# A change to a kernel

A Trainium2 kernel in raw Bass. Each change is traced through the code before it is run; then its result is given, and at the end why.

## The inputs

From the reference program:

~~~python
D_MODEL = 1024
BATCH = 1
SEQ = 256
DEPTH = 2
CHUNK = 64
Q_BLOCK = 128
N_GROUPS = 4
GROUP_WIDTH = D_MODEL // N_GROUPS
D_MIX = N_GROUPS * GROUP_WIDTH
HEAD_DIM = 64
N_HEADS_G = GROUP_WIDTH // HEAD_DIM
DIFF_D = HEAD_DIM // 2
Q_LORA = 256
KV_LORA = 128
QK_NOPE = 64
QK_ROPE = 32
V_HEAD = HEAD_DIM
ROPE_THETA = 10000.0
IDX_HEADS = 8
IDX_DIM = 32
TOPK_MAX = 256
BAND_CHUNKS = 8
REL_CLIP = 128
D_FF = 2816
N_EXPERTS = 8
TOP_K = 2
D_FF_EXPERT = 3584
N_DENSE = (DEPTH + 1) // 2
N_MOE = DEPTH // 2
EPS = 1e-6
IN_LAYOUT = (
    ('a_q', N_HEADS_G * 2 * DIFF_D), ('a_k', N_HEADS_G * 2 * DIFF_D), ('a_v', N_HEADS_G * 2 * DIFF_D),
    ('b_qd', Q_LORA), ('b_kvd', KV_LORA), ('b_kr', QK_ROPE),
    ('c_q', GROUP_WIDTH), ('c_k', GROUP_WIDTH), ('c_v', GROUP_WIDTH),
    ('c_qi', IDX_HEADS * IDX_DIM), ('c_ki', IDX_DIM), ('c_wi', IDX_HEADS),
    ('d_q', GROUP_WIDTH), ('d_k', GROUP_WIDTH), ('d_v', GROUP_WIDTH),
)
DEPTH_2 = 1
N_HEADS_NA = 8
GRID_W = 64
def setup_inputs(seed=0):
    out = dict(first_inputs(seed))
    for name, value in second_inputs(seed + 1).items():
        if name != "x":
            out[name + "_2"] = value
    return out
def setup_inputs(seed=0):
    import zlib
    import numpy as np
    out = dict(_drawn_inputs(seed))
    spreads = {}
    factors = {'mla_q_norm_g': 8.0, 'band_rel_bias': 2.978, 'ffn2_post_g_2': 3.524}
    for name, (base, spread) in spreads.items():
        noise = np.random.default_rng([zlib.crc32(name.encode()), seed]).standard_normal(out[name].shape)
        drawn = base * np.exp(spread * noise) if base else spread * noise
        out[name] = jnp.asarray(drawn.astype(out[name].dtype))
    for name, factor in factors.items():
        out[name] = (out[name] * factor).astype(out[name].dtype)
    return out
~~~

## The kernel

This version passes the check below. Parts that the changes do not touch are left out, as marked.

~~~python
import math
from contextlib import ExitStack
import concourse.bass as bass
import numpy as np
from concourse import mybir
F32 = mybir.dt.float32
F32R = mybir.dt.float32r
BF16 = mybir.dt.bfloat16
I32 = mybir.dt.int32
ALU = mybir.AluOpType
ACT = mybir.ActivationFunctionType
AX_X = mybir.AxisListType.X
P = 128
T = 256
NB = T // P
D = 1024
KT = D // P
CHW = 2048
RING = 6
PIECE = CHW // 2
SPLITS = 4
ADA_RING = 2
LAYERS = 2
D_IN, D_IN_PAD = 3016, 3072
FW = 256
FF_STEPS = 2816 // FW
EX_STEPS = 3584 // FW
EXPERTS = 8
EPS = 1e-6
MASK = -1e30
TAKEN = -3.0e38
N_SEL = 64
HD = 64
A_Q, A_K, A_V, B_QD, B_KVD, B_KR = 0, 256, 512, 768, 1024, 1152
C_Q, C_K, C_V, C_QI, C_KI, C_WI, D_Q, D_K, D_V = 1184, 1440, 1696, 1952, 2208, 2240, 2248, 2504, 2760
B_UQ = B_QD
B_UKV = A_Q
C_WORK = B_QD + P
C_KIREP = B_QD
GEMM_GROUPS = [6, 2, 6, 2, 6, 2]
FF_CHUNKS, EX_CHUNKS = 3 * FF_STEPS, 3 * EX_STEPS
# ... lines 42 to 46 left out
MOE_CHUNK = OUT1_CHUNK + 4
FFN1_CHUNK = MOE_CHUNK + EXPERTS * EX_CHUNKS
QKV_CHUNK = FFN1_CHUNK + FF_CHUNKS
OUT2_CHUNK = QKV_CHUNK + 12
FFN2_CHUNK = OUT2_CHUNK + 4
N_CHUNKS = FFN2_CHUNK + FF_CHUNKS
GEMM_CHUNK = [IN0_CHUNK, OUT0_CHUNK, IN1_CHUNK, OUT1_CHUNK, QKV_CHUNK, OUT2_CHUNK]
FFN_CHUNK = [FFN0_CHUNK, FFN1_CHUNK, FFN2_CHUNK]
EX_TOTAL = EXPERTS * EX_CHUNKS
assert EX_CHUNKS % RING == 0 and 2 * RING % SPLITS == 0 and EX_STEPS % 2 == 0
N_WORK = 8448
HTH_AT, HTL_AT = 5120, 5632
ADA_AHEAD = [(0, 0), (0, CHW), (0, 2 * CHW), (1, 0), (1, CHW), (1, 2 * CHW)]
ADA_CHUNKS = LAYERS * 6 * 4
ADA_EARLY = 8
ADA_MID = 26
ADA_IN_B = 5
COL = {}
# ... lines 65 to 69 left out
N_COLS = _at
XG_AT, YE_AT, PS_AT, WS_AT, CT_AT = 2048, 3072, 4096, 4352, 4608
Z_WORDS = 6 * D + ADA_RING * CHW
NA_AT, DIL_AT, TRI_AT, IOTA_AT, RW_AT, LNM_AT, RT_AT = 0, 4096, 8192, 8320, 8448, 8512, 9024
FS_WORDS = 1536
def head_slot(h):
    return (h % 2) * 2 + h // 2
class Group:
    def __init__(self, kind, half, layer, gi):
        self.kind, self.half, self.layer, self.gi = kind, half, layer, gi
        self.units, self.fill0, self.n_fills = [], 0, 0
class Unit:
    def __init__(self, kind, b, part, g, su):
        self.kind, self.b, self.part, self.g, self.layer, self.su = kind, b, part, g, g.layer, su
        self.nk = P * (b + 1) if g.layer < LAYERS else T
        self.bi = self.pu = self.idx = self.comb = None
        self.first_of_group = not g.units
def attention_plan():
    groups, units = [], []
    count = {"su": 0, "bi": 0, "pu": 0, "fill": 0, "idx": 0, "comb": 0}
    def take(name):
        count[name] += 1
        return count[name] - 1
    for layer in range(LAYERS + 1):
        kinds = "ABCD" if layer < LAYERS else ["N0", "N1", "L0", "L1"]
# ... lines 95 to 97 left out
        for g in groups[first:]:
            g.fill0 = count["fill"]
            g.n_fills = {"A": 2, "B": 10, "C": 4, "D": 2, "N": 2, "L": 2}[g.kind]
            count["fill"] += g.n_fills
        for g in groups[first:]:
            todo = {"A": [("A", b, c) for b in range(NB) for c in range(2)],
                    "C": [("I", b, hg) for b in range(NB) for hg in range(2)] + [("C", b, 0) for b in range(NB)]}
            for kind, b, part in todo.get(g.kind, [(g.kind, b, 0) for b in range(NB)]):
# ... lines 106 to 108 left out
                else:
                    u.bi = take("bi")
                    if not (kind == "A" and part == 0):
                        u.pu = take("pu")
                    if kind == "A" and part == 1:
                        u.comb = take("comb")
# ... lines 115 to 117 left out
GROUPS, UNITS = attention_plan()
N_CONST = 8
SPLIT_NO = {t: t if t < 5 else t - 1 for t in range(10) if t != 5}
NORM_NO = {0: 1, 2: 2, 3: 3, 5: 4, 6: 5, 7: 6, 8: 7, 9: 8}
SQUARES = {0: 2, 2: 4, 3: 6, 5: 8, 6: 10, 7: 12, 8: 16, 9: 18}
X_READY = {2: 1, 3: 2, 5: 3, 6: 5, 7: 6, 9: 7}
def release(u):
    if u.kind == "I":
        return "idx", u.idx + 1
    if u.kind == "A" and u.part == 1:
        return "comb", u.comb + 1
    return "pT", (UNITS[u.su + 1] if u.kind == "A" else u).pu + 1
def piece_no(chunk, half=0):
    return 2 * chunk + half
def fill_part(u):
    if u.g.gi + 1 == len(GROUPS) or GROUPS[u.g.gi + 1].layer != u.layer:
        return None
    g, i = GROUPS[u.g.gi + 1], u.g.units.index(u)
    parts = [(0, 4), (4, 6), (6, 8), (8, 10)] if g.kind == "B" else [(0, g.n_fills)]
    return (g, *parts[i]) if i < len(parts) else None
def last_of_group(u):
    return u is u.g.units[-1]
def units_of(layer):
    return [u for u in UNITS if u.layer == layer]
def pu_end(layer):
    return max(u.pu for u in UNITS if u.layer == layer and u.pu is not None) + 1
def stream_turns(eng, n_steps, per_step, first_chunk, body):
    per_turn = RING // per_step
    turns = n_steps // per_turn
    if turns > 1:
        with eng.Fori(0, turns) as turn:
            for s in range(per_turn):
                body(first_chunk + s * per_step, turn, s)
    else:
        turns = 0
    for s in range(turns * per_turn, n_steps):
        body(first_chunk + s * per_step, 0, s)
def program(nc, d):
    with ExitStack() as ctx:
        def sb(name, shape, dt=F32):
            return ctx.enter_context(nc.sbuf_tensor(name, shape, dt))
        def sem(name):
            return ctx.enter_context(nc.semaphore(name))
        arena = sb("arena", [P, N_WORK + NB * D_IN_PAD])
        arena_at = nc.sbuf_base - 4 * (N_WORK + NB * D_IN_PAD)
        def split(name, shape, word):
            return nc.alloc_sbuf_tensor_at(name, [P] + shape, F32R, offset=arena_at + 4 * word)
        WH = split("weights_high", [SPLITS, PIECE], 0)
        WL = split("weights_low", [SPLITS, PIECE], SPLITS * PIECE)
        hTH = split("hT_high", [NB, 2, P], N_WORK + HTH_AT)
        hTL = split("hT_low", [NB, 2, P], N_WORK + HTL_AT)
        XTH = sb("xt_high", [P, KT, T], F32R)
        XTL = sb("xt_low", [P, KT, T], F32R)
        ring = sb("ring", [P, RING, CHW])
        X = sb("X", [P, NB, D])
        XN = sb("XN", [P, NB, D])
        gate_mix = sb("gate_mix", [P, D])
        gate_ffn = sb("gate_ffn", [P, D])
        Z = sb("Z", [P, Z_WORDS])
# ... lines 177 to 179 left out
        FS = sb("FS", [P, FS_WORDS])
# ... lines 181 to 198 left out
        ps = ctx.enter_context(nc.psum_tensor("ps", [P, 8, 512], F32))
        QK = arena[:, 0:4096].rearrange("p (g n) -> p g n", g=2)
        PR = arena[:, 4096:6144].rearrange("p (u s k) -> p u s k", u=2, s=4)
        PT = arena[:, 6144:7168].rearrange("p (h b q) -> p h b q", h=4, b=NB)
        UQ = arena[:, 7168:7936].rearrange("p (k n) -> p k n", k=2)
        UKV = arena[:, 7936:8448]
        proj_words = arena[:, N_WORK:]
        PROJ = proj_words.rearrange("p (b n) -> p b n", b=NB)
        XT = proj_words[:, 0:KT * T].rearrange("p (k n) -> p k n", k=KT)
        YB = proj_words[:, 0:NB * D].rearrange("p (b n) -> p b n", b=NB)
        XG = proj_words[:, XG_AT:XG_AT + D].rearrange("p (k s) -> p k s", k=KT)
        YE = proj_words[:, YE_AT:YE_AT + D]
        PSEL = proj_words[:, PS_AT:PS_AT + T].rearrange("p (b s) -> p b s", b=NB)
        WSEL = proj_words[:, WS_AT:WS_AT + T].rearrange("p (b s) -> p b s", b=NB)
        CT = proj_words[:, CT_AT:CT_AT + T].rearrange("p (b s) -> p b s", b=NB)
# ... lines 214 to 223 left out
        def rt(i, n):
            return Z[:, RT_AT + i:RT_AT + i + n]
# ... lines 226 to 240 left out
        XGH = XTH[:, 0:4, :].rearrange("p a (c s) -> p (a c) s", c=2)
        XGL = XTL[:, 0:4, :].rearrange("p a (c s) -> p (a c) s", c=2)
        hbuf = FS[:, 512:1024].rearrange("p (b n) -> p b n", b=2)
        KB = FS[:, 0:768].rearrange("p (b h n) -> p b h n", b=2, h=4)
        KI4 = FS[:, 0:1024].rearrange("p (h n) -> p h n", h=4)
        SEL = [FS[:, 1280:1408], FS[:, 1024:1280]]
        TR = FS[:, 1280:1536].rearrange("p (i h n) -> p i h n", i=4, h=4)
        junk = FS[:, 1280:1536]
        lam_in = FS[:, 0:256].rearrange("p (l n) -> p l n", l=LAYERS)
        lam_pr = FS[:, 256:384].rearrange("p (l n) -> p l n", l=LAYERS)
        zero = sb("zero", [1, P], BF16)
        finite = unit[0:1, :].bitcast(BF16)
        full = [sem(f"ring_full{i}") for i in range(RING)]
        hi_ready, lo_ready, piece_done = sem("hi_ready"), sem("lo_ready"), sem("piece_done")
# ... lines 255 to 273 left out
        scores, biased, probs, combined, idx_added = (sem(n) for n in ("scores", "biased", "probs", "combined", "idx_added"))
        pT_ps, pT_ready, o_ps, mixed = (sem(n) for n in ("pT_ps", "pT_ready", "o_ps", "mixed"))
        route_ps, route_max, route_exp, route_sel, rank_ps, route_ready = (
            sem(n) for n in ("route_ps", "route_max", "route_exp", "route_sel", "rank_ps", "route_ready"))
        dve_chain, root_in, root_out, half_ready = (sem(n) for n in ("dve_chain", "root_in", "root_out", "half_ready"))
# ... lines 279 to 292 left out
        def chunk_loaded(eng, m, local, turn):
            before = (MOE_CHUNK if m["sweep"] == 0 else 0) + local
            eng.wait_ge(m["full"][(MOE_CHUNK + local) % RING], turn * 16 + 16 * (before // RING + 1))
        def expert_piece(local, half):
            return (ring[:, (MOE_CHUNK + local) % RING, half * PIECE:(half + 1) * PIECE],
                    piece_no(MOE_CHUNK + local, half) % SPLITS)
        block = ctx.enter_context(nc.Block())
        @block.sync
        def _(sp):
            sp.dma_start(X[:, :, :], d["x"].rearrange("a (b p) n -> p (a b) n", p=P)).then_inc(x_in, 16)
            def load_chunks(first, count):
                def load(n, turn, s):
                    sp.wait_ge(lo_ready, turn * (2 * RING) + piece_no(n - RING, 2))
                    src = stream[bass.ds(turn * RING + n, 1)].rearrange("a p n -> (a p) n")
                    sp.dma_start(ring[:, n % RING, :], src).then_inc(full[n % RING], 16)
                stream_turns(sp, count, 1, first, load)
            for n in range(RING):
                if n in (0, 2):
# ... lines 311 to 333 left out
        def _(pool):
            def load_ada(a, turn=0):
                before = a - ADA_RING if a >= ADA_EARLY + ADA_RING else a - ADA_EARLY
                pool.wait_ge(ada_used, turn * ADA_RING + (before + 1))
                src = ada[bass.ds(turn * ADA_RING + a, 1)].rearrange("a p n -> (a p) n")
                pool.dma_start(ada_ring[:, a % ADA_RING, :], src).then_inc(ada_full[a % ADA_RING], 16)
            def load_adas(first, count):
                with pool.Fori(0, count // ADA_RING) as turn:
                    for a in range(first, first + ADA_RING):
                        load_ada(a, turn)
            roots = [0]
            def root(lo, hi):
                roots[0] += 1
                pool.wait_ge(root_in, roots[0])
                pool.tensor_tensor(rstd[:, lo:hi], rstd[:, lo:hi], minus_half[:, lo:hi], ALU.pow).then_inc(root_out, 1)
            def attention_roots():
                root(0, 4)
                for b in range(NB):
                    root(4, 8)
            for a in range(ADA_RING):
                pool.dma_start(ada_ring[:, a, :], ada[a]).then_inc(ada_full[a], 16)
            for i, dst in enumerate(ada_places):
                pool.dma_start(dst, ada[ADA_RING + i]).then_inc(ada_ahead[i], 16)
            pool.memset(minus_half[:, :], -0.5).then_inc(half_ready, 1)
            pool.wait_ge(half_ready, 1)
            load_adas(ADA_EARLY, ADA_RING)
            root(0, 2)
            us = units_of(0)
            for n, u in enumerate(us):
                if n == 0:
                    root(0, 4)
                    for a in range(ADA_EARLY, ADA_EARLY + ADA_IN_B):
                        load_ada(a + ADA_RING)
                a = ADA_EARLY + ADA_IN_B + n
                if a < ADA_MID:
                    load_ada(a + ADA_RING)
                if n >= 1 and us[n - 1].comb is not None:
                    root(4, 8)
            root(0, 2)
            load_adas(ADA_RING + ADA_MID, ADA_CHUNKS - ADA_RING - ADA_MID)
            root(0, 2)
            attention_roots()
            pool.wait_ge(mod_ready, 12)
            pool.dma_start(Z[:, TRI_AT:TRI_AT + 2 * P], d["tri_iota"]).then_inc(late_in, 16)
            pool.dma_start(Z[:, RW_AT:RW_AT + 64], d["router"]).then_inc(late_in, 16)
            pool.dma_start(Z[:, LNM_AT:LNM_AT + 512], d["lnm"]).then_inc(late_in, 16)
            pool.dma_start(Z[:, NA_AT:NA_AT + 4096], d["na"]).then_inc(late_in, 16)
            pool.dma_start(Z[:, DIL_AT:DIL_AT + 4096], d["dil"]).then_inc(late_in, 16)
            root(0, 2)
            pool.dma_start(final_g, d["rows"][4:5, :].broadcast_to([P, D])).then_inc(rows_in, 16)
            pool.dma_start(f1_post_g, d["rows"][5:6, :].broadcast_to([P, D])).then_inc(rows_in, 16)
            pool.wait_ge(x_ready, 8)
            pool.dma_start(gate_mix[:, :], d["rows"][6:7, :].broadcast_to([P, D])).then_inc(rows_in2, 16)
            pool.dma_start(gate_ffn[:, :], d["rows"][7:8, :].broadcast_to([P, D])).then_inc(rows_in2, 16)
            for lo, hi in ((4, 6), (0, 2), (4, 6), (0, 2), (0, 4), (4, 6), (0, 2), (4, 6)):
                root(lo, hi)
        @block.tensor
        def _(pe):
            def mark(s):
                nc.tensor.matmul(ps[0:1, 7, 0:2], zero[:, 0:1], finite[:, 0:2], start=True, stop=True,
                                 skip_group_check=True).then_inc(s, 1)
            def transpose_x(t):
                for j in range(4):
                    for kt in (2 * j, 2 * j + 1):
                        for b in range(NB):
                            m = nc.tensor.transpose(ps[:, j, (kt % 2) * T + b * P:(kt % 2) * T + (b + 1) * P],
                                                    XN[:, b, kt * P:(kt + 1) * P], ident[:, :])
                    m.then_inc(xt_ps, 1)
            def product(out, xh, xl, at, n, last):
                slot, c = at
                wh, wl = WH[:, slot, c:c + 512], WL[:, slot, c:c + 512]
                nc.tensor.matmul(out, xh, wh, start=n, stop=False, skip_group_check=True)
                nc.tensor.matmul(out, xh, wl, start=False, stop=False, skip_group_check=True)
                return nc.tensor.matmul(out, xl, wh, start=False, stop=last, skip_group_check=True)
            def up_piece(chunk, half, turn, banks, pair):
                pe.wait_ge(lo_ready, turn * (2 * RING) + (piece_no(chunk, half) + 1))
                for b in range(NB):
                    for i in range(2):
                        kt = 2 * pair + i
                        xs = slice(b * P, (b + 1) * P)
                        m = product(ps[:, banks[b], :], XTH[:, kt, xs], XTL[:, kt, xs],
                                    (piece_no(chunk, half) % SPLITS, i * 512), kt == 0, kt == KT - 1)
                m.then_inc(piece_done, 1)
            def gemm(g):
                for q in range(GEMM_GROUPS[g]):
                    if q >= 2:
                        pe.wait_ge(gemm_out, 2 * sum(GEMM_GROUPS[:g]) + 2 * (q - 1))
                    banks = [4 + 2 * (q % 2) + b for b in range(NB)]
                    for pair in range(4):
                        up_piece(GEMM_CHUNK[g] + 2 * q + pair // 2, pair % 2, 0, banks, pair)
            def clear_y(banks):
                for j in banks:
                    nc.tensor.matmul(ps[:, j, :], zero[:, :], finite, start=True, stop=False,
                                     skip_group_check=True)
            def ffn(i):
                n0 = FFN_CHUNK[i]
                h0 = FF_STEPS * i
                clear_y(range(4))
                def turn_both():
                    for b in range(NB):
                        for f in range(2):
                            m = nc.tensor.transpose(ps[:, 6 + b, f * P:(f + 1) * P], hbuf[:, b, f * P:(f + 1) * P], ident[:, :])
                    m.then_inc(hT_ps, 1)
                def down_piece(chunk, f, turn, last):
                    pe.wait_ge(lo_ready, turn * (2 * RING) + (piece_no(chunk, f) + 1))
                    for b in range(NB):
                        for half in range(2):
                            m = product(ps[:, 2 * b + half, :], hTH[:, b, f, :], hTL[:, b, f, :],
                                        (piece_no(chunk, f) % SPLITS, half * 512), False, last and f == 1)
                    m.then_inc(piece_done, 1)
                for pair in range(4):
                    up_piece(n0 + pair // 2, pair % 2, 0, (4, 5), pair)
                def step(n, turn, s):
                    k = turn * 2 + (h0 + 1 + s)
                    for pair in range(4):
                        if pair == 0:
                            pe.wait_ge(h_ready, k)
                        up_piece(n + pair // 2, pair % 2, turn, (4, 5), pair)
                        if pair == 0:
                            turn_both()
                    pe.wait_ge(hT_ready, k)
                    for f in range(2):
                        down_piece(n + 2, f, turn, False)
# ... lines 457 to 460 left out
                for f in range(2):
                    down_piece(n0 + FF_CHUNKS - 1, f, 0, True)
            def mod_columns(first, count, fills_before, ada_needed):
                pe.wait_ge(ada_used, ada_needed)
                if fills_before:
                    pe.wait_ge(mod_ready, fills_before)
                for i, m6 in enumerate(range(first, first + count)):
                    for j in range(KT):
                        c = i * KT + j
                        m = nc.tensor.matmul(ps[:, 6, c:c + 1], ada_acc[:, m6, j * P:(j + 1) * P], ones[:, 0:1],
                                             start=True, stop=True)
                m.then_inc(mod_ps, 1)
            def mod_rows(m6, fills_before):
                for half in range(2):
                    pe.wait_ge(mod_ready, fills_before + half)
                    nc.tensor.matmul(ps[:, 6, :], ones[:, :], ada_acc[:, m6, half * 512:(half + 1) * 512],
                                     start=True, stop=True).then_inc(mod_ps, 1)
            def fills(g, first, end):
                qk = QK[:, g.gi % 2, :]
                f = g.fill0
                def wanted(i):
                    return first <= i < end
                def begin(f):
                    if f >= 1:
                        pe.wait_ge(filled, f)
                def tiles(srcs):
                    for i, src in enumerate(srcs):
                        for b in range(NB):
                            a = src(b)
                            m = nc.tensor.transpose(ps[0:a.shape[-1], 7, i * T + b * P:i * T + (b + 1) * P], a, ident[:, :])
                    return m
                def pair(col):
                    return [lambda b, c=c: PROJ[:, b, c:c + P] for c in (col, col + P)]
# ... lines 494 to 507 left out
                    begin(f)
                    pe.wait_ge(c_ready, g.layer + 1)
                    tiles([lambda b: PROJ[:, b, C_KIREP:C_KIREP + P]]).then_inc(fill_ps, 1)
                if g.kind == "B":
                    if wanted(0):
                        begin(f)
                        pe.wait_ge(latent_in, 32 * (g.layer + 1))
                        pe.wait_ge(b_normed, g.layer + 1)
                        tiles(pair(B_QD)).then_inc(fill_ps, 1)
                    if wanted(1):
                        begin(f + 1)
                        tiles([lambda b: PROJ[:, b, B_KVD:B_KVD + P]]).then_inc(fill_ps, 1)
                    for b in range(NB):
                        if wanted(2 + b):
                            begin(f + 2 + b)
                            for kt in range(2):
                                m = nc.tensor.matmul(ps[:, 7, 0:384], qk[:, kt * T + b * P:kt * T + (b + 1) * P], UQ[:, kt, :],
                                                     start=kt == 0, stop=kt == 1)
                            m.then_inc(fill_ps, 1)
                    for b in range(NB):
                        if wanted(4 + b):
                            begin(f + 4 + b)
                            nc.tensor.matmul(ps[:, 7, :], qk[:, 512 + b * P:512 + (b + 1) * P], UKV,
                                             start=True, stop=True).then_inc(fill_ps, 1)
                    for j in range(2):
                        if wanted(6 + j):
                            begin(f + 6 + j)
                            if j == 0:
                                pe.wait_ge(b_roped, g.layer + 1)
                            tiles([lambda b, h=h: PROJ[:, b, B_UQ + 96 * h:B_UQ + 96 * (h + 1)]
                                   for h in (2 * j, 2 * j + 1)]).then_inc(fill_ps, 1)
                    for j in range(2):
                        if wanted(8 + j):
                            begin(f + 8 + j)
                            tiles([lambda b, h=h: KB[:, b, h, :] for h in (2 * j, 2 * j + 1)]).then_inc(fill_ps, 1)
            def score(u):
                qk = QK[:, u.g.gi % 2, :]
                pe.wait_ge(filled, u.g.fill0 + u.g.n_fills)
                if u.su >= 2:
                    pe.wait_ge(probs, u.su - 1)
                j0 = 2 * (u.su % 2)
                for h in range(4):
                    s = head_slot(h)
                    out = ps[:, j0 + s // 2, (s % 2) * T:(s % 2) * T + u.nk]
                    q0 = u.b * P
                    if u.kind == "I":
                        lhs, rhs = qk[:, (4 + u.part) * T + q0:(4 + u.part) * T + q0 + P], KI4[:, h, 0:u.nk]
                    elif u.kind == "B":
                        lhs, rhs = qk[0:96, h * T + q0:h * T + q0 + P], qk[0:96, D + h * T:D + h * T + u.nk]
                    else:
                        p0, rows = (h % 2) * HD, HD
                        if u.kind == "A":
                            p0, rows = p0 + 32 * u.part, 32
                        tq, tk = h // 2, 2 + h // 2
                        lhs = qk[p0:p0 + rows, tq * T + q0:tq * T + q0 + P]
                        rhs = qk[p0:p0 + rows, tk * T:tk * T + u.nk]
                    m = nc.tensor.matmul(out, lhs, rhs, start=True, stop=True)
                m.then_inc(scores, 1)
            def values(u):
                src = PR[:, (u.su - 1) % 2 if u.kind == "A" else u.su % 2]
                if u.kind == "A":
                    pe.wait_ge(combined, u.comb + 1)
                else:
                    pe.wait_ge(probs, u.su + 1)
                for h in range(4):
                    for kb in range(u.nk // P):
                        m = nc.tensor.transpose(ps[:, 4 + h // 2, (h % 2) * T + kb * P:(h % 2) * T + (kb + 1) * P],
                                                src[:, head_slot(h), kb * P:(kb + 1) * P], ident[:, :])
                m.then_inc(pT_ps, 1)
                pe.wait_ge(pT_ready, u.pu + 1)
                if u.pu >= 1:
                    pe.wait_ge(mixed, u.pu)
                for h in range(4):
                    for kb in range(u.nk // P):
                        if u.kind == "B":
                            c = B_UKV + h * P + HD
                        else:
                            c = {"A": A_V, "C": C_V, "D": D_V, "N": 2 * D, "L": 2 * D + 512}[u.kind] + (4 * u.g.half + h) * HD
                        m = nc.tensor.matmul(ps[:, 6, h * HD:(h + 1) * HD], PT[:, h, kb, :], PROJ[:, kb, c:c + HD],
                                             start=kb == 0, stop=kb == u.nk // P - 1)
                m.then_inc(o_ps, 1)
            def attention(layer):
                us = units_of(layer)
                pe.wait_ge(gemm_out, 2 * sum(GEMM_GROUPS[:2 * layer + 1]))
                fills(us[0].g, 0, us[0].g.n_fills)
                score(us[0])
                for n, u in enumerate(us):
                    part = fill_part(u)
                    if part and last_of_group(u):
                        fills(*part)
                    if n + 1 < len(us):
                        score(us[n + 1])
                    if part and not last_of_group(u):
                        fills(*part)
                    if u.pu is not None:
                        values(u)
            def route():
                pe.wait_ge(late_in, 16 * 5)
                for b in range(NB):
                    for kt in range(KT):
                        m = nc.tensor.matmul(ps[:, 7, b * 8:(b + 1) * 8], XT[:, kt, b * P:(b + 1) * P], router[:, kt, :],
                                             start=kt == 0, stop=kt == KT - 1)
                m.then_inc(route_ps, 1)
                pe.wait_ge(route_sel, 1)
                nc.tensor.matmul(ps[:, 7, 0:8], tri, r_sel[:, 0, :], start=True, stop=True)
                nc.tensor.matmul(ps[:, 7, 8:16], tri, r_sel[:, 1, :], start=True, stop=False)
                nc.tensor.matmul(ps[:, 7, 8:16], ones[:, :], r_sel[:, 0, :], start=False, stop=True)
                nc.tensor.matmul(ps[:, 7, 16:24], ones[:, :], r_sel[:, 0, :], start=True, stop=False)
                nc.tensor.matmul(ps[:, 7, 16:24], ones[:, :], r_sel[:, 1, :], start=False, stop=True).then_inc(rank_ps, 1)
            def experts(m):
                def piece(local, half, turn, e_pieces):
                    pe.wait_ge(m["lo_ready"], turn * (2 * RING) + e_pieces + (m["first"] + 2 * local + half + 1))
                    return expert_piece(local, half)[1]
                def ups(local, par, turn, e_pieces, pairs):
                    for pair in pairs:
                        slot = piece(local + pair // 2, pair % 2, turn, e_pieces)
                        for i in range(2):
                            kt = 2 * pair + i
                            mm = product(ps[:, 4 + par, :], XGH[:, kt, :], XGL[:, kt, :], (slot, i * 512),
                                         kt == 0, kt == KT - 1)
                        mm.then_inc(m["piece_done"], 1)
                def turn_h(par):
                    for f in range(2):
                        mm = nc.tensor.transpose(ps[:, 6 + par, f * P:(f + 1) * P], hbuf[:, par, f * P:(f + 1) * P], ident[:, :])
                    mm.then_inc(m["hT_ps"], 1)
                def downs(local, par, turn, e_pieces, last):
                    for f in range(2):
                        slot = piece(local, f, turn, e_pieces)
                        for half in range(2):
                            mm = product(ps[:, half, :], hTH[:, par, f, :], hTL[:, par, f, :], (slot, half * 512),
                                         False, last and f == 1)
                        mm.then_inc(m["piece_done"], 1)
                def gather(number):
                    pe.wait_ge(m["psel"], number)
                    for j in range(KT):
                        for b in range(NB):
                            mm = nc.tensor.matmul(ps[:, 2 + j // 4, (j % 4) * P:(j % 4 + 1) * P],
                                                  XN[:, b, j * P:(j + 1) * P], PSEL[:, b, :], start=b == 0, stop=b == 1)
                    mm.then_inc(m["xg_ps"], 1)
                def scatter(number):
                    pe.wait_ge(m["ye_ready"], number)
                    for b in range(NB):
                        for half in range(2):
                            mm = nc.tensor.matmul(ps[:, 2 - 2 * b + half, :], CT[:, b, :], YE[:, half * 512:(half + 1) * 512],
                                                  start=True, stop=True)
                        mm.then_inc(m["sc_ps"], 1)
                clear_y(range(2))
# ... lines 655 to 658 left out
                with pe.Fori(0, EXPERTS) as e:
# ... lines 660 to 686 left out
                    for b in range(NB):
                        mm = nc.tensor.transpose(ps[:, 6, b * P:(b + 1) * P], WSEL[:, b, :], ident[:, :])
                    mm.then_inc(m["ct_ps"], 1)
                    gather(e + 2)
                    pe.wait_ge(m["hT_ready"], k_e + EX_STEPS)
                    downs(EX_CHUNKS - 1, 1, 0, e_pieces, True)
                scatter(EXPERTS + 1)
                pe.wait_ge(m["sc_added"], 2 * EXPERTS + 2)
# ... lines 695 to 744 left out
        def _(act):
            def loads(pairs, s):
                for dst, src in pairs:
                    act.dma_start(dst, src).then_inc(s, 16)
# ... lines 749 to 776 left out
            def split_hi(chunk, half, turn=0):
                if half == 0:
                    act.wait_ge(full[chunk % RING], turn * 16 + 16 * (chunk // RING + 1))
                p = piece_no(chunk, half)
                if p >= SPLITS:
                    act.wait_ge(piece_done, turn * (2 * RING) + (p - SPLITS + 1))
                act.activation(WH[:, p % SPLITS, :], ring[:, chunk % RING, half * PIECE:(half + 1) * PIECE],
                               ACT.Copy).then_inc(hi_ready, 1)
            def ahead_hi(first):
                for half in range(SPLITS):
                    split_hi(first + half // 2, half % 2)
            def xt_split_hi(t):
                for j in range(4):
                    act.wait_ge(xt_full, 4 * SPLIT_NO[t] + j + 1)
                    act.activation(XTH[:, 2 * j:2 * j + 2, :], XT[:, 2 * j:2 * j + 2, :], ACT.Copy).then_inc(xt_hi, 1)
            def gemm_copy(g):
                dst = PROJ if g % 2 == 0 else YB
                def copy_out(q):
                    act.wait_ge(piece_done, piece_no(GEMM_CHUNK[g] + 2 * q + 1, 2))
                    for b in range(NB):
                        act.activation(dst[:, b, q * 512:(q + 1) * 512], ps[:, 4 + 2 * (q % 2) + b, :],
                                       ACT.Copy).then_inc(gemm_out, 1)
# ... lines 799 to 805 left out
            def ffn(i):
                h0 = FF_STEPS * i
                n0 = FFN_CHUNK[i]
                def silu_both(n, turn):
                    act.wait_ge(piece_done, turn * (2 * RING) + piece_no(n + 1, 2))
                    act.activation(sgt[:, :, :], ps[:, 4:6, 0:FW], ACT.Silu).then_inc(silu_ready, 1)
                def hT_high(k):
                    act.wait_ge(hT_ps, k)
                    act.activation(hTH[:, :, :, :].rearrange("p b f n -> p b (f n)"), ps[:, 6:8, 0:2 * P],
                                   ACT.Copy).then_inc(hT_hi, 1)
                def step(n, turn, k):
                    split_hi(n, 0, turn)
                    silu_both(n - 2 if isinstance(k, int) and k == h0 + 1 else n - 3, turn)
                    split_hi(n, 1, turn)
                    for half in range(2):
                        split_hi(n + 1, half, turn)
                    hT_high(k)
                    for half in range(2):
                        split_hi(n + 2, half, turn)
# ... lines 825 to 832 left out
                for b in range(NB):
                    act.activation(YB[:, b, :], ps[:, 2 * b:2 * b + 2, :].rearrange("p j n -> p (j n)"), ACT.Copy).then_inc(y_out, 1)
            def result_squares(src, number, s, count):
                for b in range(NB):
                    act.wait_ge(s, count - 1 + b)
                    act.activation(XN[:, b, :], src[:, b, :], ACT.Square,
                                   accum_out=ss[:, 4 + b:5 + b]).then_inc(res_sq, 1)
            def copy_fills(g, first, end):
                qk = QK[:, g.gi % 2, :]
                f = g.fill0
                def fill(f, dst, src, scale=1.0, last=True):
                    if not first <= f - g.fill0 < end:
                        return
                    act.wait_ge(fill_ps, f + 1)
                    ins = act.activation(dst, src, ACT.Copy, scale=scale)
                    if last:
                        ins.then_inc(filled, 1)
# ... lines 850 to 891 left out
            def copy_pT(u):
                act.wait_ge(pT_ps, u.pu + 1)
                src = ps[:, 4:6, :].rearrange("p j (h k) -> p (j h) k", h=2)
                act.activation(PT.rearrange("p h b q -> p h (b q)")[:, :, 0:u.nk], src[:, :, 0:u.nk],
                               ACT.Copy).then_inc(pT_ready, 1)
            def attention(layer):
                us = units_of(layer)
                copy_fills(us[0].g, 0, us[0].g.n_fills)
                probabilities(us[0])
                for n, u in enumerate(us):
                    if fill_part(u):
                        copy_fills(*fill_part(u))
                    if n + 1 < len(us):
                        probabilities(us[n + 1])
                    if u.pu is not None:
                        copy_pT(u)
            def route():
                act.wait_ge(route_max, 1)
                for b in range(NB):
                    act.activation(r_exp[:, b, :], r_logit[:, b, 0:8], ACT.Exp, bias=r_nv1[:, b:b + 1])
                    ins = act.activation(r_e2[:, b:b + 1], r_top[:, b, 1:2], ACT.Exp, bias=r_nv1[:, b:b + 1])
                ins.then_inc(route_exp, 1)
            def experts(m):
                def hi(local, half, turn, e_pieces, e_turns):
                    raw, slot = expert_piece(local, half)
                    if half == 0:
                        chunk_loaded(act, m, local, turn + e_turns)
                    act.wait_ge(m["piece_done"], turn * (2 * RING) + e_pieces + (m["freed"] + 2 * local + half - SPLITS + 1))
                    act.activation(WH[:, slot, :], raw, ACT.Copy).then_inc(m["hi_ready"], 1)
                def silu(last, par, turn, e_pieces):
                    act.wait_ge(m["piece_done"], turn * (2 * RING) + e_pieces + (m["freed"] + 2 * last + 2))
                    act.activation(sgt[:, par, :], ps[:, 4 + par, 0:FW], ACT.Silu).then_inc(m["silu_ready"], 1)
                def hT_high(par, k):
                    act.wait_ge(m["hT_ps"], k)
                    act.activation(hTH[:, par].rearrange("p f n -> p (f n)"), ps[:, 6 + par, 0:2 * P],
                                   ACT.Copy).then_inc(m["hT_hi"], 1)
                def gathered(number):
                    act.wait_ge(m["xg_ps"], number)
                    for j in range(KT):
                        ins = act.activation(XG[:, j, :], ps[:, 2 + j // 4, (j % 4) * P:(j % 4 + 1) * P], ACT.Identity,
                                             scale=xscale[:, j:j + 1], bias=modc[:, 16 + j:17 + j])
                    ins.then_inc(m["xg_full"], 1)
                    act.wait_ge(m["xg_full"], number)
                    act.activation(XGH, XG, ACT.Copy).then_inc(m["xg_hi"], 1)
                def copy_ye():
                    act.activation(YE, ps[:, 0:2, :].rearrange("p j n -> p (j n)"), ACT.Copy).then_inc(m["ye_ready"], 1)
# ... lines 938 to 1033 left out
        def _(dve):
            linked = [0]
            def link(ins):
                linked[0] += 1
                ins.then_inc(dve_chain, 1)
                dve.wait_ge(dve_chain, linked[0])
# ... lines 1040 to 1058 left out
            def mod_columns_add(first, layer, number):
                dve.wait_ge(mod_ps, number)
                at = COL["ada_b"] + 48 * layer + 8 * first
                to = 0 if first == 0 else 16
                link(nc.vector.tensor_tensor(modc[:, to:to + 16], ps[:, 6, 0:16], cols[:, at:at + 16], ALU.add))
                g = COL["mix_g" if first == 0 else "ffn_g"] + 8 * layer
                return to, g
            def mod_columns(first, layer, number):
                to, g = mod_columns_add(first, layer, number)
                nc.vector.tensor_copy(ps[0:1, 6, 0:1], modc[0:1, 0:1]).then_inc(mod_ready, 1)
            def set_xscale(first, layer):
                to = 0 if first == 0 else 16
                g = COL["mix_g" if first == 0 else "ffn_g"] + 8 * layer
                link(nc.vector.scalar_tensor_tensor(xscale[:, :], modc[:, to + 8:to + 16], 1.0, cols[:, g:g + 8],
                                                    ALU.add, ALU.mult))
            def mod_rows(gate, bias, number):
                for half in range(2):
                    dve.wait_ge(mod_ps, number + half)
                    cs = slice(half * 512, (half + 1) * 512)
                    nc.vector.tensor_tensor(gate[:, cs], ps[:, 6, :], bias[:, cs], ALU.add).then_inc(mod_ready, 1)
            roots = [0]
            def inverse_root(*parts):
                for out, sums, width in parts:
                    ins = nc.vector.tensor_scalar(out, sums, 1.0 / width, EPS, ALU.mult, ALU.add)
                roots[0] += 1
                ins.then_inc(root_in, 1)
                dve.wait_ge(root_out, roots[0])
# ... lines 1086 to 1124 left out
            def split_lo(chunk, half, turn=0):
                p = piece_no(chunk, half)
                dve.wait_ge(hi_ready, turn * (2 * RING) + (p + 1))
                nc.vector.tensor_tensor(WL[:, p % SPLITS, :], ring[:, chunk % RING, half * PIECE:(half + 1) * PIECE],
                                        WH[:, p % SPLITS, :].bitcast(F32), ALU.subtract).then_inc(lo_ready, 1)
            def ahead_lo(chunk):
                for half in range(2):
                    split_lo(chunk, half)
            def gemm_lo(g):
                for p in range(SPLITS, 4 * GEMM_GROUPS[g]):
                    split_lo(GEMM_CHUNK[g] + p // 2, p % 2)
            def add_gated(gate, s, count):
                for b in range(NB):
                    dve.wait_ge(s, count - 1 + b)
                    link(nc.vector.tensor_tensor(YB[:, b, :], YB[:, b, :], gate[:, :], ALU.mult))
                    nc.vector.tensor_tensor(X[:, b, :], X[:, b, :], YB[:, b, :], ALU.add).then_inc(x_ready, 1)
            def add_normed(row, number, factor):
                dve.wait_ge(res_sq, 2 * number)
                inverse_root((rstd[:, 4:6], ss[:, 4:6], D))
                for b in range(NB):
                    link(nc.vector.scalar_tensor_tensor(YB[:, b, :], YB[:, b, :], rstd[:, 4 + b:5 + b], row,
                                                        ALU.mult, ALU.mult))
                    nc.vector.scalar_tensor_tensor(X[:, b, :], YB[:, b, :], factor, X[:, b, :], ALU.mult,
                                                   ALU.add).then_inc(x_ready, 1)
            def ffn(i):
                h0, n0 = FF_STEPS * i, FFN_CHUNK[i]
                def h_both(k):
                    dve.wait_ge(silu_ready, k)
                    nc.vector.tensor_tensor(hbuf[:, :, :], sgt[:, :, :], ps[:, 4:6, FW:2 * FW], ALU.mult).then_inc(h_ready, 1)
                def hT_low(k):
                    dve.wait_ge(hT_hi, k)
                    nc.vector.tensor_tensor(hTL[:, :, :, :].rearrange("p b f n -> p b (f n)"), ps[:, 6:8, 0:2 * P],
                                            hTH[:, :, :, :].rearrange("p b f n -> p b (f n)").bitcast(F32),
                                            ALU.subtract).then_inc(hT_ready, 1)
# ... lines 1159 to 1180 left out
            def bias_table(u):
                at = 0 if u.b == 0 else 512
                if u.kind in "AC":
                    return alibi[:, at:at + 4 * u.nk].rearrange("p (s k) -> p s k", s=4)
                if u.kind == "D":
                    return band[:, at:at + 4 * u.nk].rearrange("p (s k) -> p s k", s=4)
                if u.kind == "B":
                    at = 0 if u.b == 0 else 128
                    return cmask[:, at:at + u.nk].unsqueeze(1).broadcast_to([P, 4, u.nk])
                return (na_bias if u.kind == "N" else dil_bias)[:, u.b, u.g.half]
            def bias(u):
                par = u.su % 2
                dve.wait_ge(scores, u.su + 1)
                if u.kind == "D" and u.layer == 1 and u.b == 0:
                    dve.wait_ge(layer_in, 16)
                src = ps[:, 2 * par:2 * par + 2, :].rearrange("p j (s k) -> p (j s) k", s=2)[:, :, 0:u.nk]
                scale = {"A": 32 ** -0.5, "B": 96 ** -0.5}.get(u.kind, HD ** -0.5)
                link(nc.vector.scalar_tensor_tensor(src, src, scale, bias_table(u), ALU.mult, ALU.add))
                if u.kind == "C":
                    link(nc.vector.tensor_tensor(src, src, SEL[u.b].unsqueeze(1).broadcast_to([P, 4, u.nk]), ALU.add))
                nc.vector.tensor_reduce(nmax[:, par, :], src, AX_X, ALU.max, negate=True).then_inc(biased, 1)
            def index_add(u):
                par, b, nk = u.su % 2, u.b, u.nk
# ... lines 1204 to 1222 left out
            def finish(u):
# ... lines 1224 to 1227 left out
                dve.wait_ge(probs, u.su + 1)
                done = [v.pu for v in UNITS[:max(u.su - 1, 0)] if v.pu is not None]
                if done:
                    dve.wait_ge(mixed, done[-1] + 1)
# ... lines 1232 to 1245 left out
            def store(u):
                dve.wait_ge(o_ps, u.pu + 1)
                c = {"A": 0, "B": 256, "C": 512, "D": 768, "N": 0, "L": 512}[u.kind] + 256 * u.g.half
                dst = XN[:, u.b, c:c + 256].rearrange("p (h e) -> p h e", h=4)
# ... lines 1250 to 1262 left out
            def rope(x, b):
                n = x.shape[1]
                cos = cossin[:, b, 0, :].unsqueeze(1).broadcast_to([P, n, 16])
                sin = cossin[:, b, 1, :].unsqueeze(1).broadcast_to([P, n, 16])
                x1, x2 = x[:, :, 0:16], x[:, :, 16:32]
                nc.vector.tensor_tensor(TR[:, 0, 0:n], x1, cos, ALU.mult)
                nc.vector.tensor_tensor(TR[:, 1, 0:n], x2, sin, ALU.mult)
                nc.vector.tensor_tensor(TR[:, 2, 0:n], x1, sin, ALU.mult)
                link(nc.vector.tensor_tensor(TR[:, 3, 0:n], x2, cos, ALU.mult))
                nc.vector.tensor_tensor(x1, TR[:, 0, 0:n], TR[:, 1, 0:n], ALU.subtract)
                link(nc.vector.tensor_tensor(x2, TR[:, 2, 0:n], TR[:, 3, 0:n], ALU.add))
            def prepare_rope(g):
                dve.wait_ge(filled, g.fill0 + 6)
                for b in range(NB):
                    q = PROJ[:, b, B_UQ:B_UQ + 384].rearrange("p (h n) -> p h n", h=4)
                    rope(q[:, :, 64:96], b)
                    rope(PROJ[:, b, B_KR:B_KR + 32].unsqueeze(1), b)
                    kv = PROJ[:, b, B_UKV:B_UKV + 512].rearrange("p (h n) -> p h n", h=4)
                    nc.vector.tensor_copy(KB[:, b, :, 0:64], kv[:, :, 0:64])
                    ins = nc.vector.tensor_copy(KB[:, b, :, 64:96],
                                                PROJ[:, b, B_KR:B_KR + 32].unsqueeze(1).broadcast_to([P, 4, 32]))
                ins.then_inc(b_roped, 1)
# ... lines 1285 to 1304 left out
            def attention(layer):
# ... lines 1306 to 1308 left out
                for n, u in enumerate(us):
# ... lines 1310 to 1316 left out
                    if layer == 0 and ADA_EARLY + ADA_IN_B + n < ADA_MID:
                        ada_step(ADA_EARLY + ADA_IN_B + n)
                    if n >= 1 and us[n - 1].pu is not None:
                        store(us[n - 1])
                store(us[-1])
# ... lines 1322 to 1351 left out
                def lo(local, half, turn, e_pieces):
                    raw, slot = expert_piece(local, half)
                    dve.wait_ge(m["hi_ready"], turn * (2 * RING) + e_pieces + (m["first"] + 2 * local + half + 1))
                    nc.vector.tensor_tensor(WL[:, slot, :], raw, WH[:, slot, :].bitcast(F32),
                                            ALU.subtract).then_inc(m["lo_ready"], 1)
                def h_product(par, k):
                    dve.wait_ge(m["silu_ready"], k)
                    nc.vector.tensor_tensor(hbuf[:, par, :], sgt[:, par, :], ps[:, 4 + par, FW:2 * FW],
                                            ALU.mult).then_inc(m["h_ready"], 1)
                def hT_low(par, k):
                    dve.wait_ge(m["hT_hi"], k)
                    nc.vector.tensor_tensor(hTL[:, par].rearrange("p f n -> p (f n)"), ps[:, 6 + par, 0:2 * P],
                                            hTH[:, par].rearrange("p f n -> p (f n)").bitcast(F32),
                                            ALU.subtract).then_inc(m["hT_ready"], 1)
                def gathered_lo(number):
                    dve.wait_ge(m["xg_hi"], number)
                    nc.vector.tensor_tensor(XGL, XG, XGH.bitcast(F32), ALU.subtract).then_inc(m["xg_ready"], 1)
                def take_rank(column):
                    return nc.vector.tensor_scalar(r_rk, r_rank[:, :, column].rearrange("p b a -> p (b a)"),
                                                   -float(P) * m["sweep"], None, ALU.add)
                def select():
                    for b in range(NB):
                        ins = nc.vector.tensor_scalar(PSEL[:, b, :], iota, r_rk[:, b:b + 1], None, ALU.is_equal)
                    ins.then_inc(m["psel"], 1)
                def add_scattered(number):
                    for b in range(NB):
                        dve.wait_ge(m["sc_ps"], number + b)
                        nc.vector.tensor_tensor(YB[:, b, :], YB[:, b, :],
                                                ps[:, 2 - 2 * b:4 - 2 * b, :].rearrange("p j n -> p (j n)"),
                                                ALU.add).then_inc(m["sc_added"], 1)
# ... lines 1382 to 1427 left out
            def lambdas():
# ... lines 1429 to 1436 left out
                for l in range(LAYERS):
# ... lines 1438 to 1441 left out
                    link(nc.vector.tensor_scalar(gdiff[:, l, :], gdiff[:, l, :], 1.0 - lam_init, None, ALU.mult))
            nc.vector.memset(zero[:, :], 0.0).then_inc(zero_ready, 1)
            dve.wait_ge(csilu_ready, 1)
            for a in range(ADA_EARLY):
# ... lines 1446 to 1520 left out
def product_chunks(w, groups):
    w = np.pad(w, ((0, 0), (0, groups * 512 - w.shape[1])))
    return w.reshape(2, 4, P, groups, 512).transpose(3, 0, 2, 1, 4).reshape(2 * groups, P, CHW)
def ffn_chunks(w1, w3, w2):
    steps = w1.shape[1] // FW
    up = np.stack([w1.reshape(2, 4, P, steps, FW), w3.reshape(2, 4, P, steps, FW)], axis=4)
    up = up.transpose(3, 0, 2, 1, 4, 5).reshape(steps, 2, P, CHW)
    down = w2.reshape(steps, 2, P, D).transpose(0, 2, 1, 3).reshape(steps, 1, P, CHW)
    out = np.empty((3 * steps, P, CHW), np.float32)
    out[0:2] = up[0]
    mid = out[2:-1].reshape(steps - 1, 3, P, CHW)
    mid[:, 0:2] = up[1:]
    mid[:, 2:3] = down[:-1]
    out[-1] = down[-1, 0]
    return out
def columns(v):
    return v.reshape(-1, P).T
def slotted(table):
    order = [h for s in range(4) for h in range(4) if head_slot(h) == s]
    t = table.reshape(-1, 4, NB, P, T)[:, order]
    return t.transpose(3, 2, 0, 1, 4)
def causal_pack(t):
    return np.concatenate([t[:, 0, 0, :, 0:P].reshape(P, -1), t[:, 1, 0].reshape(P, -1)], axis=1)
# ... lines 1544 to 1595 left out
def kernel(**inputs):
    import concourse.bacc as bacc
    from concourse.bass_utils import run_bass_kernel_spmd
    nc = bacc.Bacc("TRN2", target_bir_lowering=False, num_devices=1)
    arrays = {f"in_{n}": a for n, a in arrays_of(inputs).items()}
    aps = {n[3:]: nc.dram_tensor(n, a.shape, F32, kind="ExternalInput").ap() for n, a in arrays.items()}
    aps["out"] = nc.dram_tensor("out", (1, T, D), F32, kind="ExternalOutput").ap()
    program(nc, aps)
    r = run_bass_kernel_spmd(nc, [arrays], core_ids=[0])
    return r.results[0]["out"]
~~~

## The check

Each version is built for the chip and then run in the instruction-level simulator with its race detector on. The run must end, and the outputs must be finite and agree with the reference within bounds. A version can fail by a data race, a semaphore race, a deadlock, NaN or inf, wrong values, a read of memory that it has not written, or a refusal by the build. The simulator fills memory that was never written with NaN and refuses most reads of bytes that still belong to an earlier tile.

## Change 1, to the kernel above

~~~diff
--- before.py
+++ after.py
@@ -392,6 +392,10 @@
             def mark(s):
                 nc.tensor.matmul(ps[0:1, 7, 0:2], zero[:, 0:1], finite[:, 0:2], start=True, stop=True,
                                  skip_group_check=True).then_inc(s, 1)
+            def stay_busy(count, bank):
+                for _ in range(count):
+                    nc.tensor.matmul(ps[:, bank, 256:512], zero[:, :], finite[:, 0:256], start=True, stop=True,
+                                     skip_group_check=True)
             def transpose_x(t):
                 for j in range(4):
                     for kt in (2 * j, 2 * j + 1):
@@ -565,6 +569,7 @@
                 m.then_inc(scores, 1)
             def values(u):
                 src = PR[:, (u.su - 1) % 2 if u.kind == "A" else u.su % 2]
+                stay_busy(6, 5)
                 if u.kind == "A":
                     pe.wait_ge(combined, u.comb + 1)
                 else:
@@ -574,9 +579,10 @@
                         m = nc.tensor.transpose(ps[:, 4 + h // 2, (h % 2) * T + kb * P:(h % 2) * T + (kb + 1) * P],
                                                 src[:, head_slot(h), kb * P:(kb + 1) * P], ident[:, :])
                 m.then_inc(pT_ps, 1)
-                pe.wait_ge(pT_ready, u.pu + 1)
                 if u.pu >= 1:
                     pe.wait_ge(mixed, u.pu)
+                stay_busy(6, 6)
+                pe.wait_ge(pT_ready, u.pu + 1)
                 for h in range(4):
                     for kb in range(u.nk // P):
                         if u.kind == "B":
~~~

### Trace

1. Hunk by hunk.
 - Hunk 1 defines `stay_busy(count, bank)`: matmuls of `zero[:, :]` (bf16, [1, 128]) by `finite[:, 0:256]` into `ps[:, bank, 256:512]`, with start and stop true and no increment.
 - Hunk 2 puts `stay_busy(6, 5)` at the head of `values`, ahead of the `combined`/`probs` wait; it touches bank 5.
 - Hunk 3 moves the `pT_ready` wait below the `mixed` wait and puts `stay_busy(6, 6)` between them; it touches bank 6.

2. Operand legality. K is 1 partition, M is 128 and N is 256, and the output is 256 fp32 words inside one bank. `clear_y` already multiplies the same `zero` by the whole of `finite` into 512 columns, so `finite` has 512 bf16 columns and 0:256 is in range. Both operands are bf16 on partition 0. `skip_group_check=True` is given. The shapes are legal.

3. Are the operand bytes written before the first trip? `zero` is written by `nc.vector.memset(zero[:, :], 0.0)`, printed ahead of the whole DVE ADA loop. Before `values`, PE has passed `gemm_out` in `attention`. That counter follows products which waited on `lo_ready`, incremented by later DVE instructions. The memset is therefore ordered before the read even if the `zero_ready` wait is in the left-out lines. `finite` is row 0 of `unit`, whose declaration and writer are left out. `clear_y` needs all its 512 bf16 halves to be non-NaN, because zero times NaN would poison Y; that fits a constant tile better than computed fp32 scratch. Its load cannot be confirmed from the print, so a residual doubt stays.

4. Bank 5 at pu = 0, layer 0. Earlier contents are gemm results in banks 4 to 7. `pe.wait_ge(gemm_out, 2 * sum(GEMM_GROUPS[:1]))` is a wait for 12, so all 6 groups of two ACT copies are done. Nothing printed in attention reads bank 5 before the transposes: scores use banks 0 to 3, fills use bank 7 and outputs use bank 6. The new write meets no reader.

5. Bank 5 on a middle trip, pu = k. The only printed reader is `copy_pT` of pu k-1, reading `ps[:, 4:6, :]`. Does moving the `pT_ready` wait lose this? In trip k-1 PE still executes `pe.wait_ge(pT_ready, u.pu + 1)`, now for k, before the value matmuls, and so before trip k's `stay_busy(6, 5)`. The last unit behaves the same way. At layers 1 and 2 the first trip follows a gemm whose `gemm_out` wait covers bank 5 again. That closes the conflict with ACT.

6. Can the junk reach PT? With nk = 128, transposes rewrite columns 256:384 of bank 5 for head 3, and 384:512 keeps junk. The copy takes `src[:, :, 0:u.nk]`, which omits it. With nk = 256 all of 256:512 is rewritten. Transposes and matmuls both run on PE, and the Trainium skill's TensorE page says MATMULs start and complete in program order, so the junk lands first.

7. Bank 6. The reader of trip k-1 is DVE in `store`, after `o_ps`. The second `stay_busy` sits below `pe.wait_ge(mixed, u.pu)`, the same guard the value matmuls had for this bank. At pu = 0 there is no `mixed` wait. Gemm reads are closed by `gemm_out`. Any DVE read of bank 6 from modulation placed earlier is behind `probs` or `combined`, because DVE's `biased` work precedes them, and that wait still stands above. The new write is ordered.

8. Accumulation bits. The Trainium skill's PSUM page says a start matmul clears bits over the whole bank and its quadrants. Is a group open in bank 5 or 6? The bank 6 groups run h by h, each from kb == 0 to its stop, and `stay_busy(6, 6)` precedes all of them. Bank 5 holds only transposes. Fills keep their accumulation in bank 7. No partial sum is lost.

9. The swapped waits. `pT_ready` for k+1 comes from ACT after `pT_ps`, which PE has already incremented. `mixed` for k comes from DVE after the previous `o_ps`. Neither needs work that PE issues between the two waits, so both are met in either order, and both still precede the reads of PT and the writes of 0:256. Did `stay_busy` alter any count? It increments nothing.

10. Left out are `index_add`, `finish` and part of `store`; DVE scratch in bank 5 there cannot be excluded, though no printed line suggests it. The riskiest new access is the bank 5 write ahead of the `probs` wait, closed by the preceding trip's `pT_ready` wait. The remaining doubt is the writer of `unit`. The forecast is a pass.

Verdict before the run: it passes the check (chance of passing: 83 in 100).

### Result

The version passed the check. It also gave the right result on a Trainium2 chip.

## Why change 1 passed

A near version failed with a data race:

~~~text
PsumBankConflict: PSUM bank conflict (core 0): PE WRITE(ps) and the earlier DVE READ(ps) both use PSUM bank 6, partitions 0-31, and nothing orders them: the earlier instruction is DVE instruction #141 and engine PE is only synchronized with DVE instructions through #137.
Prior Instruction I-6606 : DVE TensorCopy wait:S[o_ps]>=1 out=[dt.float32@XN_set:[[2048, 128], [1, 256]]] in=[dt.float32@ps_set+3072:[[4096, 128], [1, 256]]]  update:S[dve_chain]++1
[cut]
~~~

From that version to this one:

~~~diff
--- before.py
+++ after.py
@@ -393,7 +393,7 @@
                 nc.tensor.matmul(ps[0:1, 7, 0:2], zero[:, 0:1], finite[:, 0:2], start=True, stop=True,
                                  skip_group_check=True).then_inc(s, 1)
-            def stay_busy(count):
+            def stay_busy(count, bank):
                 for _ in range(count):
-                    nc.tensor.matmul(ps[:, 6, 256:512], zero[:, :], finite[:, 0:256], start=True, stop=True,
+                    nc.tensor.matmul(ps[:, bank, 256:512], zero[:, :], finite[:, 0:256], start=True, stop=True,
                                      skip_group_check=True)
             def transpose_x(t):
@@ -570,5 +570,5 @@
             def values(u):
                 src = PR[:, (u.su - 1) % 2 if u.kind == "A" else u.su % 2]
-                stay_busy(6)
+                stay_busy(6, 5)
                 if u.kind == "A":
                     pe.wait_ge(combined, u.comb + 1)
@@ -580,8 +580,8 @@
                                                 src[:, head_slot(h), kb * P:(kb + 1) * P], ident[:, :])
                 m.then_inc(pT_ps, 1)
-                stay_busy(6)
-                pe.wait_ge(pT_ready, u.pu + 1)
                 if u.pu >= 1:
                     pe.wait_ge(mixed, u.pu)
+                stay_busy(6, 6)
+                pe.wait_ge(pT_ready, u.pu + 1)
                 for h in range(4):
                     for kb in range(u.nk // P):
~~~

The change breaks most easily at bank 6. DVE's `store` copies the previous output out of it after `o_ps`, and PE may get ahead of that copy. `pe.wait_ge(mixed, u.pu)` now stands above `stay_busy(6, 6)`, so the filler has the guard that the value matmuls already had.

The near version called `stay_busy(6)` at the head of `values` and again before the `mixed` wait. Its message names a PE write to bank 6 with nothing ordering it after DVE #141, a TensorCopy behind `S[o_ps]>=1`. PE was synchronized only through #137. The writer is likely the head call of the next unit with a `pu`; the message does not print it.

The head filler now writes bank 5. Its reader in attention is `copy_pT`, and the preceding trip passed `pe.wait_ge(pT_ready, u.pu + 1)` before its value matmuls. On a layer's first trip the `gemm_out` wait covers the gemm copies. The filler's columns 256:512 are overwritten by the transposes or left out by `src[:, :, 0:u.nk]`. The disjoint columns 256:512 did not save the near version in bank 6. The message gives the conflict by bank and partitions, and the Trainium skill's PSUM page says that disjoint columns of one bank and quadrant still collide.

The trace in hindsight. Steps 5 and 7 decide it. Step 5 closes bank 5 with the preceding trip's `pT_ready` wait, and step 7 closes bank 6 with `pe.wait_ge(mixed, u.pu)`, the order whose absence the near run reports. Recounted, the layer 0 `gemm_out` wait is 2 * 6 = 12, and with nk = 128 head 3 fills columns 256:384 of bank 5. Step 3's view of `unit` was a guess about left-out lines, and step 10 left bank 5 scratch in `index_add` and `finish` open. The simulator pass settles both for the check: no unwritten read and no bank conflict was reported. The chip run shows a right result there too.

To carry over. When filler matmuls are added to a PSUM bank, find the last access, read or write, to that whole bank on every other engine and check that PE's wait for it stands above the filler, even where the columns are disjoint.
